# A change to a kernel

A Trainium2 kernel in Tile for eight cores. Each change is traced through the code before it is run; then its result is given, and at the end why.

## The inputs

From the reference program:

~~~python
D_MODEL = 2048
BATCH = 1
SEQ = 512
DEPTH = 1
CHUNK = 64
N_META = 16
QB = 128
N_BUCKETS = 32
MAX_DISTANCE = 128
A_HEADS = 8
A_HEAD_DIM = 128
KV_RANK = 256
IDX_HEADS = 16
IDX_DIM = 64
TOPK_MAX = 256
B_HEADS = 8
B_QK_DIM = 64
B_V_DIM = 128
A_WIDTH = A_HEADS * A_HEAD_DIM
B_WIDTH = B_HEADS * B_V_DIM
IN_SIZES = (A_WIDTH, KV_RANK, A_WIDTH, IDX_HEADS * IDX_DIM, IDX_DIM, IDX_HEADS,
            2 * B_HEADS * B_QK_DIM, 2 * B_HEADS * B_QK_DIM, B_WIDTH, B_WIDTH,
            D_MODEL, D_MODEL)
IN_WIDTH = (3 * A_WIDTH + KV_RANK + IDX_HEADS * IDX_DIM + IDX_DIM + IDX_HEADS
            - A_WIDTH + 4 * B_HEADS * B_QK_DIM + 2 * B_WIDTH + 2 * D_MODEL)
EPS = 1e-6
kernel_name = "chunk_causal_dsa_diffattn_gated_hybrid"
_drawn_inputs = setup_float32
def setup_float32(seed: int = 0) -> dict:
    key = jax.random.key(0)
    ks = jax.random.split(key, 18)
    f32 = jnp.float32
    nrm = lambda k, shape, s: jax.random.normal(k, shape, f32) * s
    L = DEPTH
    return {
        "x": nrm(ks[0], (BATCH, SEQ, D_MODEL), 1.0),
        "meta_tokens": nrm(ks[1], (N_META, D_MODEL), 1.0),
        "rel_bias": nrm(ks[2], (N_BUCKETS, A_HEADS + B_HEADS), 0.5),
        "pre_norm_w": 1.0 + nrm(ks[3], (L, D_MODEL), 0.02),
        "w_in": nrm(ks[4], (L, D_MODEL, IN_WIDTH), D_MODEL ** -0.5),
        "kv_norm_w": 1.0 + nrm(ks[5], (L, KV_RANK), 0.02),
        "w_uk": nrm(ks[6], (L, KV_RANK, A_HEADS, A_HEAD_DIM), KV_RANK ** -0.5),
        "w_uv": nrm(ks[7], (L, KV_RANK, A_HEADS, A_HEAD_DIM), KV_RANK ** -0.5),
        "idx_k_norm_w": 1.0 + nrm(ks[8], (L, IDX_DIM), 0.02),
        "idx_k_norm_b": nrm(ks[9], (L, IDX_DIM), 0.02),
        "diff_lambda": nrm(ks[10], (L, 4, B_QK_DIM), 0.1),
        "diff_subln_w": 1.0 + nrm(ks[11], (L, B_V_DIM), 0.02),
        "w_o_a": nrm(ks[12], (L, A_WIDTH, D_MODEL), A_WIDTH ** -0.5),
        "w_o_b": nrm(ks[13], (L, B_WIDTH, D_MODEL), B_WIDTH ** -0.5),
        "w_out": nrm(ks[14], (L, D_MODEL, D_MODEL), D_MODEL ** -0.5),
        "post_norm_w": 1.0 + nrm(ks[15], (L, D_MODEL), 0.02),
    }
def setup_float32(seed=0):
    import zlib
    import numpy as np
    out = dict(_drawn_inputs(seed))
    spreads = {}
    factors = {'kv_norm_w': 8.0,
     'idx_k_norm_w': 4.185,
     'idx_k_norm_b': 4.735,
     'diff_subln_w': 3.893,
     'post_norm_w': 3.881}
    for name, (base, spread) in spreads.items():
        noise = np.random.default_rng([zlib.crc32(name.encode()), seed]).standard_normal(out[name].shape)
        drawn = base * np.exp(spread * noise) if base else spread * noise
        out[name] = __import__('jax').numpy.asarray(drawn.astype(out[name].dtype))
    for name, factor in factors.items():
        out[name] = (out[name] * factor).astype(out[name].dtype)
    return out
def setup_inputs():
    return {k: jnp.asarray(v).astype(jnp.bfloat16) for k, v in setup_float32(0).items()}
~~~

## The kernel

This version passes the check below.

~~~python
import math
import numpy as np
import ml_dtypes
import concourse.bass as bass
from concourse import mybir
BF = mybir.dt.bfloat16
F16 = mybir.dt.float16
F32 = mybir.dt.float32
ACT = mybir.ActivationFunctionType
OP = mybir.AluOpType
GROUP = [list(range(8))]
EPS = 1e-6
NEG = -1e30
T = 528
MAX8 = (("core_a", "core_b", "hbm"))
def input_shard_spec():
    return {
        "x": (None, MAX8, None),
        "w_uk": (None, None, MAX8, None),
        "w_uv": (None, None, MAX8, None),
        "w_o_a": (None, None, MAX8),
        "w_o_b": (None, None, MAX8),
        "w_out": (None, None, MAX8),
        "post_norm_w": (None, MAX8),
    }
def _onehot():
    rel = np.arange(-527, 129)
    n = np.abs(rel)
    large = 8 + np.floor(np.log(np.maximum(n, 1) / 8.0) / math.log(16.0) * 8 + 1e-9).astype(int)
    b = np.where(rel > 0, 16, 0) + np.where(n < 8, n, np.minimum(large, 15))
    oh = np.zeros((32, 656), np.float32)
    oh[b, np.arange(656)] = 1.0
    return oh.astype(ml_dtypes.bfloat16)
def _rankmask():
    m = np.zeros((8, T), np.float32)
    for c in range(8):
        m[c, 80 + 64 * c:] = NEG
    return m
def kernel(tc, ins, outs):
    with tc.sbuf_pool(name="sb", bufs=1) as sb, tc.psum_pool(name="ps", bufs=1) as ps, tc.manual_schedule():
        _body(tc, ins, outs, sb, ps)
def _body(tc, ins, outs, sb, ps):
    nc = tc.nc
    x = ins["x"]
    w_in = ins["w_in"]
    ds = bass.ds
    pe, act, dve, pool = nc.tensor, nc.scalar, nc.vector, nc.gpsimd
    c_ident = nc.inline_tensor(np.eye(128, dtype=np.float32), "c_ident")
    c_onehot = nc.inline_tensor(_onehot(), "c_onehot")
    c_rmask = nc.inline_tensor(_rankmask(), "c_rmask")
    fd = nc.dram_tensor("fd", [128, 656], BF)
    fd2 = nc.dram_tensor("fd2", [128, 656], BF)
    def mm_ps(dt=F32):
        return ps.tile([128, 512 if dt == F32 else 1024], dt, tag="mm", bufs=3, name="mmps")
    def s_ps(dt=F32):
        return ps.tile([128, 1024], dt, tag="s", bufs=2, name="sps")
    def po_ps():
        return ps.tile([128, 512], F32, tag="po", bufs=1, name="pops")
    def rsq(dst, src, n, p0, p1, w=1):
        dve.tensor_scalar(dst, src, 1.0 / n, EPS, OP.mult, OP.add)
        pool.tensor_tensor(dst, dst, mhalf[p0:p1, 0:w], OP.pow)
    kto = sb.tile([128, 2, 64], F16, tag="w1", bufs=4, name="kto")
    kto2 = sb.tile([128, 2, 64], F16, name="kto2")
    own = sb.tile([80, 2048], BF, tag="w1", bufs=4, name="own")
    nc.sync.dma_start(out=own[0:64, :], in_=x[0])
    nc.sync.dma_start(out=own[64:80, :], in_=ins["meta_tokens"][:, :])
    idf = sb.tile([128, 128], F32, name="idf")
    act.dma_start(out=idf[:], in_=c_ident[:, :])
    gin = sb.tile([16, 128], BF, name="gin")
    act.dma_start(out=gin[:], in_=ins["pre_norm_w"][0].rearrange("(k p) -> k p", p=128))
    wr = w_in[0].rearrange("(k p) c -> p k c", p=128)
    w_ck = sb.tile([128, 16, 256], BF, tag="wo", bufs=1, name="w_ck")
    nc.sync.dma_start(out=w_ck[:], in_=wr[:, :, 1024:1280])
    w_iq = []
    for c in range(4):
        w = sb.tile([128, 4, 1104], BF, tag="w2", bufs=4, name="w_iq")
        nc.sync.dma_start(out=w[:], in_=wr[:, 4 * c:4 * c + 4, 2304:3408])
        w_iq.append(w)
        if c == 1:
            pid = nc.sync.partition_id()
            rbc = sb.tile([32, 2], BF, name="rbc")
            nc.sync.dma_start(out=rbc[:, 0:1], in_=ins["rel_bias"][:, ds(pid, 1)])
            nc.sync.dma_start(out=rbc[:, 1:2], in_=ins["rel_bias"][:, ds(pid + 8, 1)])
            oneh = sb.tile([32, 656], BF, name="oneh")
            nc.sync.dma_start(out=oneh[:], in_=c_onehot[:, :])
    def win_cols(base, width):
        return w_in[0, :, ds(base + pid * width, width)].rearrange("(k p) c -> p k c", p=128)
    def w1(base, nm):
        w = sb.tile([128, 16, 128], BF, tag="w1", bufs=4, name=nm)
        nc.sync.dma_start(out=w[:], in_=win_cols(base, 128))
        return w
    def w2(src, nm):
        w = sb.tile([128, 16, 256], BF, tag="w2", bufs=4, name=nm)
        nc.sync.dma_start(out=w[:], in_=src)
        return w
    w_kb = w1(4432, "w_kb")
    w_vb = sb.tile([128, 16, 128], BF, tag="w1", bufs=4, name="w_vb")
    rmask = sb.tile([64, T], F32, name="rmask")
    nc.sync.dma_start(out=rmask[:], in_=c_rmask[ds(pid, 1), :].broadcast_to([64, T]))
    scr = sb.tile([128, 8], F32, name="scr")
    dve.memset(scr[:], 0.0)
    act.activation(scr[:, 0:4], scr[:, 4:8], ACT.Exp)
    kvw = sb.tile([80, 256], BF, name="kvw")
    act.dma_start(out=kvw[:], in_=ins["kv_norm_w"][0].partition_broadcast(80))
    iknw = sb.tile([80, 64], BF, name="iknw")
    act.dma_start(out=iknw[:], in_=ins["idx_k_norm_w"][0].partition_broadcast(80))
    iknb = sb.tile([80, 64], BF, name="iknb")
    act.dma_start(out=iknb[:], in_=ins["idx_k_norm_b"][0].partition_broadcast(80))
    zeros = sb.tile([128, 512], F16, name="zeros")
    dve.memset(zeros[:], 0.0)
    onesf = sb.tile([80, 128], F32, name="onesf")
    dve.memset(onesf[:], 1.0)
    mhalf = sb.tile([128, 8], F32, name="mhalf")
    dve.memset(mhalf[:], -0.5)
    idb = sb.tile([128, 128], BF, name="idb")
    idh = sb.tile([128, 128], F16, name="idh")
    gT = sb.tile([128, 16], F32, name="gT")
    uT = sb.tile([128, 16, T], F16, tag="big", bufs=1, name="uT")
    uhl = sb.tile([128, 16, 2, 80], F16, name="uhl")
    hr64 = sb.tile([64, 8, 256], BF, name="hr64")
    KT = sb.tile([128, 4, T], F16, name="KT")
    SMr = sb.tile([64, 8, T], BF, name="SMr")
    def warm(n):
        for i in range(n):
            pe.matmul(pw_[:], zeros[:, 0:128], zeros[:], start=True, stop=True)
    with tc.collective(replica_groups=GROUP, shared_outs=[uT[:], hr64[:], KT[:], SMr[:]], sems=5) as cc:
        sem = cc.sems
        spq = s_ps()
        spk = s_ps()
        pck = spk[:, 0:512]
        pik = spk[:, 512:1024]
        pw_ = po_ps()
        for g in range(2):
            pe.matmul(spq[:, 512 * g:512 * g + 512], zeros[:, 0:128], zeros[:], start=True, stop=False, skip_group_check=True)
        warm(5)
        dve.tensor_copy(idb[:], idf[:])
        pg = mm_ps(BF)
        pe.transpose(pg[:, 0:16], gin[:], idb[0:16, 0:16])
        dve.tensor_copy(gT[:], pg[:, 0:16])
        sqj = sb.tile([80, 2048], BF, tag="t4", bufs=1, name="sqj")
        st_own = sb.tile([80, 2], F32, name="st_own")
        act.activation(sqj[:, 0:1152], own[:, 0:1152], ACT.Square, accum_out=st_own[:, 0:1])
        dve.tensor_tensor_reduce(sqj[:, 1152:2048], own[:, 1152:2048], own[:, 1152:2048], 1.0, 0.0, OP.mult, OP.add, st_own[:, 1:2])
        tmpf = sb.tile([128, 4, 320], F32, tag="t5", bufs=1, name="tmpf")
        tv = [tmpf[:, c, :].rearrange("p (k f) -> p k f", k=4) for c in range(4)]
        def t1(c):
            p = mm_ps(BF)
            for k in range(4):
                pe.transpose(p[:, 80 * k:80 * k + 80], own[:, 128 * (4 * c + k):128 * (4 * c + k) + 128], idb[0:80, 0:80])
            dve.tensor_tensor(tv[c], p[:, 0:320].rearrange("p (k f) -> p k f", k=4),
                              gT[:, 4 * c:4 * c + 4].unsqueeze(2).broadcast_to([128, 4, 80]), OP.mult)
        dve.tensor_tensor(st_own[:, 0:1], st_own[:, 0:1], st_own[:, 1:2], OP.add)
        rsq(st_own[:, 0:1], st_own[:, 0:1], 2048, 0, 80)
        t1(0)
        t1(1)
        diag = sb.tile([80, 80], F32, name="diag")
        dve.tensor_scalar(diag[:], idf[0:80, 0:80], st_own[:, 0:1], None, OP.mult)
        warm(3)
        pr = mm_ps()
        pe.matmul(pr[:, 0:80], onesf[:], diag[:], start=True, stop=True)
        t1(2)
        Rb = sb.tile([128, 80], F32, name="Rb")
        dve.tensor_copy(Rb[:], pr[:, 0:80])
        warm(2)
        def t2(c):
            dve.tensor_tensor(tv[c], tv[c], Rb[:].unsqueeze(1).broadcast_to([128, 4, 80]), OP.mult)
            act.copy(uhl[:, 4 * c:4 * c + 4, 0, :], tv[c])
        t2(0)
        t1(3)
        for c in range(1, 4):
            t2(c)
        for c in range(4):
            dve.tensor_tensor(uhl[:, 4 * c:4 * c + 4, 1, :], tv[c], uhl[:, 4 * c:4 * c + 4, 0, :], OP.subtract)
        dve.tensor_copy(idh[:], idf[:])
        act.copy(uT[:, :, 0:16], uhl[:, :, 0, 64:80])
        for h in range(2):
            inc = cc.remote_dma_broadcast_einops(uT[:, 8 * h:8 * h + 8, 16:T], uhl[:, 8 * h:8 * h + 8, 0, 0:64],
                                                 remote_sem=sem[0], repeat="R p k c -> S p k (R c)")
        cc.wait_inc(sem[0], 2 * inc, acquire=[uT[:, :, 16:T]])
        for hl in range(2):
            for k in range(16):
                pe.matmul(pck[0:80, 0:256], uhl[:, k, hl, :], w_ck[:, k, :], start=hl + k == 0, stop=hl + k == 16)
        st_c = sb.tile([80, 1], F32, name="st_c")
        jk = sb.tile([80, 256], F32, name="jk")
        act.activation(jk[:], pck[0:80, 0:256], ACT.Square, accum_out=st_c[:])
        rsq(st_c[:], st_c[:], 256, 0, 80)
        pk = sb.tile([80, 4, 128], F16, name="pk")
        dve.scalar_tensor_tensor(pk[:, 2:4, :].rearrange("p a b -> p (a b)"), pck[0:80, 0:256], st_c[:, 0:1], kvw[:], OP.mult, OP.mult)
        def send_keys(f0, i, src):
            p = mm_ps(F16)
            for f in range(2):
                pe.transpose(p[:, 80 * f:80 * f + 80], pk[:, f0 + f, :], idh[0:80, 0:80])
            pv = p[:, 0:160].rearrange("p (f c) -> p f c", f=2)
            dve.tensor_copy(src[:], pv[:, :, 0:64])
            act.copy(KT[:, f0:f0 + 2, 0:16], pv[:, :, 64:80])
            inc = cc.remote_dma_broadcast_einops(KT[:, f0:f0 + 2, 16:T], src[:], remote_sem=sem[i], repeat="R p f c -> S p f (R c)")
            cc.wait_inc(sem[i], inc, acquire=[KT[:, f0:f0 + 2, 16:T]])
        for c in range(4):
            for k in range(4):
                for hl in range(2):
                    pe.matmul(pik[0:80, 0:80], uhl[:, 4 * c + k, hl, :], w_iq[c][:, k, 1024:1104], start=c + k + hl == 0, stop=c + k + hl == 7)
            for R in range(8):
                for k in range(4):
                    pe.matmul(spq[:, 128 * R:128 * R + 128], w_iq[c][:, k, 128 * R:128 * R + 128],
                              uhl[:, 4 * c + k, :, 0:64], start=False, stop=c + k == 6, skip_group_check=True)
        iw2 = sb.tile([128, 8], F32, name="iw2")
        iwb = sb.tile([64, 8], F32, name="iwb")
        iwv = pik[0:64, 64:80].rearrange("p (j e h) -> p j e h", j=4, e=2)
        dve.tensor_copy(iw2[0:64, :].rearrange("p (j h) -> p j h", j=4), iwv[:, :, 0, :])
        mu = sb.tile([80, 2], F32, name="mu")
        ikc = sb.tile([80, 64], F32, name="ikc")
        dve.tensor_scalar(ikc[:], pik[0:80, 0:64], -1.0 / 64, None, OP.mult, OP.add, accum_out=mu[:, 0:1])
        dve.tensor_copy(iwb[:].rearrange("p (j h) -> p j h", j=4), iwv[:, :, 1, :])
        pi = mm_ps()
        pe.matmul(pi[64:128, 0:8], idf[0:64, 0:64], iwb[:], start=True, stop=True)
        dve.tensor_scalar(ikc[:], pik[0:80, 0:64], mu[:, 0:1], None, OP.add)
        act.activation(jk[:, 0:64], ikc[:], ACT.Square, accum_out=mu[:, 1:2])
        rsq(mu[:, 1:2], mu[:, 1:2], 64, 0, 80)
        dve.scalar_tensor_tensor(ikc[:], ikc[:], mu[:, 1:2], iknw[:], OP.mult, OP.mult)
        dve.tensor_tensor(ikc[:], ikc[:], iknb[:], OP.add)
        dve.tensor_copy(pk[:, 0, 0:64], ikc[:])
        dve.tensor_copy(pk[:, 0, 64:128], ikc[:])
        for e in range(2):
            dve.tensor_tensor(pk[:, 1, 64 * e:64 * e + 64], ikc[:], pk[:, 0, 0:64], OP.subtract)
        act.copy(iw2[64:128, :], pi[64:128, 0:8])
        rb2 = sb.tile([32, 2, 128], BF, name="rb2")
        dve.tensor_copy(rb2[:], rbc[:].unsqueeze(2).broadcast_to([32, 2, 128]))
        F = []
        for i, dr in ((1, fd), (0, fd2)):
            fsb = sb.tile([128, 656], BF, tag="fsb", bufs=2, name="fsb")
            for c0, c1 in ((0, 512), (512, 656)):
                pf = mm_ps()
                pe.matmul(pf[:, 0:c1 - c0], rb2[:, i, :], oneh[:, c0:c1], start=True, stop=True)
                act.copy(fsb[:, c0:c1], pf[:, 0:c1 - c0])
            nc.sync.dma_start(out=dr[:, :], in_=fsb[:])
            Ft = sb.tile([128, T], BF, name="F%d" % i)
            F.append(Ft)
        FB, FA = F
        send_keys(0, 2, kto)
        send_keys(2, 3, kto2)
        inc = cc.remote_dma_broadcast_einops(hr64[:], own[0:64, :].rearrange("p (s c) -> p s c", s=8),
                                             remote_sem=sem[1], rearrange="R p S c -> S p R c")
        cc.wait_inc(sem[1], inc, acquire=[hr64[:]])
        iqr = sb.tile([128, 8, 2, 64], F16, name="iqr")
        for g in range(2):
            pq = spq[:, 512 * g:512 * g + 512].rearrange("p (r h q) -> p r h q", r=4, h=2)
            iql = sb.tile([128, 4, 64], F32, tag="iql", bufs=2, name="iql")
            act.copy(iql[:], pq[:, :, 1, :])
            dve.tensor_tensor(iql[:], pq[:, :, 0, :], iql[:], OP.add)
            act.copy(iqr[:, 4 * g:4 * g + 4, 0, :], iql[:])
            dve.tensor_tensor(iqr[:, 4 * g:4 * g + 4, 1, :], iql[:], iqr[:, 4 * g:4 * g + 4, 0, :], OP.subtract)
        w_qb = sb.tile([128, 16, 128], BF, tag="w1", bufs=4, name="w_qb")
        w_zb = sb.tile([128, 16, 128], BF, tag="w1", bufs=4, name="w_zb")
        nc.sync.dma_start(out=w_qb[:], in_=win_cols(3408, 128))
        nc.sync.dma_start(out=w_vb[:], in_=win_cols(5456, 128))
        lp = sb.tile([128, 4, 64], BF, name="lp")
        nc.sync.dma_start(out=lp[:], in_=ins["diff_lambda"][0].partition_broadcast(128))
        slw = sb.tile([128, 128], BF, name="slw")
        nc.sync.dma_start(out=slw[:], in_=ins["diff_subln_w"][0].partition_broadcast(128))
        wuk = sb.tile([128, 2, 128], BF, name="wuk")
        nc.sync.dma_start(out=wuk[:], in_=ins["w_uk"][0, :, 0, :].rearrange("(k p) c -> p k c", p=128))
        wuv = sb.tile([128, 2, 128], BF, name="wuv")
        nc.sync.dma_start(out=wuv[:], in_=ins["w_uv"][0, :, 0, :].rearrange("(k p) c -> p k c", p=128))
        nc.sync.dma_start(out=w_zb[:], in_=win_cols(6480, 128))
        nc.sync.dma_start(out=FB[:], in_=bass.AP(tensor=fd, offset=127, ap=[[655, 128], [1, T]]))
        nc.sync.dma_start(out=FA[:], in_=bass.AP(tensor=fd2, offset=127, ap=[[655, 128], [1, T]]))
        w_gb = w2(win_cols(9552, 256), "w_gb")
        w_qa = w1(0, "w_qa")
        w_ga = w2(win_cols(7504, 256), "w_ga")
        w_za = w1(1280, "w_za")
        w_o = sb.tile([128, 16, 256], BF, tag="w2", bufs=4, name="w_o")
        nc.sync.dma_start(out=w_o[:, 0:8, :], in_=ins["w_o_b"][0].rearrange("(k p) c -> p k c", p=128))
        nc.sync.dma_start(out=w_o[:, 8:16, :], in_=ins["w_o_a"][0].rearrange("(k p) c -> p k c", p=128))
        w_ou = w2(ins["w_out"][0].rearrange("(k p) c -> p k c", p=128), "w_ou")
        pw = sb.tile([128, 256], BF, name="pw")
        nc.sync.dma_start(out=pw[:], in_=ins["post_norm_w"][0].partition_broadcast(128))
        hres = sb.tile([128, 4, 256], BF, name="hres")
        for e in range(2):
            nc.sync.dma_start(out=hres[64 * e:64 * e + 64, :, :], in_=hr64[:].rearrange("p (t e) c -> p t e c", e=2)[:, :, e, :])
        qb = sb.tile([128, 512], F16, name="qb")
        kb = sb.tile([128, T], F16, name="kb")
        vb = sb.tile([128, 5, 128], F16, name="vb")
        qa = sb.tile([128, 512], F16, name="qa")
        ka = sb.tile([128, T], F16, name="ka")
        va = sb.tile([128, 5, 128], F16, name="va")
        szb = sb.tile([128, 4, 128], F16, name="szb")
        sza = sb.tile([128, 4, 128], F16, name="sza")
        sgb = sb.tile([128, 2, 512], F16, name="sgb")
        sga = sb.tile([128, 2, 512], F16, name="sga")
        def colmm(w, done):
            p = mm_ps()
            for q in range(4):
                for k in range(4 * q, 4 * q + 4):
                    pe.matmul(p[:], w[:, k, :], uT[:, k, 16:T], start=k == 0, stop=k == 15)
                if q == 3:
                    done(p)
                yield
        def tokmm(w, done):
            p = mm_ps()
            for s in range(4):
                for k in range(16):
                    pe.matmul(p[:, 128 * s:128 * s + 128], uT[:, k, 16 + 128 * s:144 + 128 * s], w[:, k, :], start=k == 0, stop=k == 15)
                if s == 3:
                    done(p)
                yield
        def scaled(dst, sc_):
            return lambda p: act.activation(dst, p[:], ACT.Copy, scale=sc_)
        def meta_mm(fn, dst, M):
            p = mm_ps()
            for k in range(16):
                fn(p, k)
            act.copy(dst, p[0:M, 0:16] if M == 128 else p[0:16, 0:128])
        def silu2(sz):
            def done(p):
                th = sb.tile([128, 512], F16, tag="th", bufs=2, name="th")
                act.activation(th[:], p[:], ACT.Tanh, scale=0.5)
                dve.scalar_tensor_tensor(sz[:].rearrange("p t d -> p (t d)"), th[:], 1.0, p[:], OP.add, OP.mult)
            return done
        def sig(g, m):
            def done(p):
                act.activation(g[:, m, :], p[:], ACT.Tanh, scale=0.5)
                dve.tensor_scalar(g[:, m, :], g[:, m, :], 0.5, 0.5, OP.mult, OP.add)
            return done
        def kvA():
            p = s_ps()
            for n in range(2):
                for k in range(2):
                    pe.matmul(p[:, 512 * n:512 * n + 264], wuk[:, k, :], KT[:, 2 + k, 264 * n:264 * n + 264], start=k == 0, stop=k == 1)
            act.copy(ka[:].rearrange("p (n f) -> p n f", n=2), p[:].rearrange("p (n f) -> p n f", n=2)[:, :, 0:264])
            p = mm_ps()
            p0 = mm_ps()
            for k in range(2):
                pe.matmul(p0[0:16, 0:128], KT[:, 2 + k, 0:16], wuv[:, k, :], start=k == 0, stop=k == 1)
            for s in range(4):
                for k in range(2):
                    pe.matmul(p[:, 128 * s:128 * s + 128], KT[:, 2 + k, 16 + 128 * s:144 + 128 * s], wuv[:, k, :], start=k == 0, stop=k == 1)
            act.activation(va[:, 1:5, :].rearrange("p a b -> p (a b)"), p[:], ACT.Copy, scale=0.5)
            act.activation(va[0:16, 0, :], p0[0:16, 0:128], ACT.Copy, scale=0.5)
        def chain():
            yield from colmm(w_kb, lambda p: act.copy(kb[:, 16:T], p[:]))
            meta_mm(lambda p, k: pe.matmul(p[:, 0:16], w_kb[:, k, :], uT[:, k, 0:16], start=k == 0, stop=k == 15), kb[:, 0:16], 128)
            yield
            yield from colmm(w_qb, scaled(qb[:], 0.125))
            yield from tokmm(w_vb, lambda p: act.copy(vb[:, 1:5, :].rearrange("p a b -> p (a b)"), p[:]))
            meta_mm(lambda p, k: pe.matmul(p[0:16, 0:128], uT[:, k, 0:16], w_vb[:, k, :], start=k == 0, stop=k == 15), vb[0:16, 0, :], 16)
            yield
            yield from tokmm(w_zb, silu2(szb))
            yield from colmm(w_gb[:, :, 0:128], sig(sgb, 0))
            yield from colmm(w_qa, scaled(qa[:], 128.0 ** -0.5))
            yield from tokmm(w_za, silu2(sza))
            yield from colmm(w_gb[:, :, 128:256], sig(sgb, 1))
            yield from colmm(w_ga[:, :, 0:128], sig(sga, 0))
            yield from colmm(w_ga[:, :, 128:256], sig(sga, 1))
        it = chain()
        def f(n):
            for _ in range(n):
                next(it, None)
        acc = sb.tile([128, T], F32, name="acc")
        for j in range(4):
            sp = [s_ps(), s_ps()]
            for hp in range(2):
                for n in range(2):
                    for a, b in ((0, 0), (1, 0), (0, 1)):
                        for e in range(2):
                            pe.matmul(sp[hp][64 * e:64 * e + 64, 512 * n:512 * n + 264],
                                      iqr[64 * hp:64 * hp + 64, 2 * j + e, a, :],
                                      KT[64 * hp:64 * hp + 64, b, 264 * n:264 * n + 264],
                                      start=(a, b) == (0, 0), stop=(a, b) == (0, 1), skip_group_check=True)
            for hp in range(2):
                rl = sb.tile([128, T], F32, tag="L", bufs=4, name="rl")
                act.activation(rl[:].rearrange("p (n f) -> p n f", n=2),
                               sp[hp][:].rearrange("p (n f) -> p n f", n=2)[:, :, 0:264], ACT.Relu)
                h = 2 * j + hp
                if h == 0:
                    dve.tensor_scalar(acc[:], rl[:], iw2[:, 0:1], None, OP.mult)
                else:
                    dve.scalar_tensor_tensor(acc[:], rl[:], iw2[:, h:h + 1], acc[:], OP.mult, OP.add)
            f((0, 2, 2, 1)[j])
        lj = sb.tile([128, 64], F32, name="lj")
        ls = sb.tile([128, 4], F32, name="ls")
        dve.tensor_tensor_reduce(lj[:], lp[:, 0, :], lp[:, 1, :], 1.0, 0.0, OP.mult, OP.add, ls[:, 0:1])
        dve.tensor_tensor_reduce(lj[:], lp[:, 2, :], lp[:, 3, :], 1.0, 0.0, OP.mult, OP.add, ls[:, 1:2])
        act.activation(ls[:, 2:4], ls[:, 0:2], ACT.Exp)
        fold = sb.tile([128, 64], F32, name="fold")
        dve.tensor_tensor(fold[:], idf[:, 0:64], idf[:, 64:128], OP.add)
        dve.memset(FB[0:64, 464:528], NEG)
        f(1)
        pfold = s_ps()
        for n in range(2):
            pe.matmul(pfold[0:64, 512 * n:512 * n + 264], fold[:], acc[:, 264 * n:264 * n + 264], start=True, stop=True)
        sc = sb.tile([64, T], F32, name="sc")
        stk = sb.tile([64, 8], F32, name="stk")
        pfv = pfold[0:64, :].rearrange("p (n f) -> p n f", n=2)[:, :, 0:264]
        scv = sc[:].rearrange("p (n f) -> p n f", n=2)
        dve.tensor_scalar(scv, pfv, 1.0, None, OP.mult, OP.min, accum_out=stk[:, 0:1])
        dve.tensor_tensor_reduce(sc[:], sc[:], rmask[:], 1.0, -3e38, OP.add, OP.max, stk[:, 1:2])
        dve.tensor_tensor(stk[:, 2:3], stk[:, 1:2], stk[:, 0:1], OP.subtract)
        dve.tensor_scalar(stk[:, 2:3], stk[:, 2:3], 1e-20, None, OP.max)
        dve.reciprocal(stk[:, 2:3], stk[:, 2:3])
        dve.tensor_scalar(sc[:], sc[:], stk[:, 0:1], stk[:, 2:3], OP.subtract, OP.mult)
        NST = 18
        tt = stk[:, 3:4]
        cnt = stk[:, 4:5]
        dve.memset(tt, 0.5)
        scj = sb.tile([64, T], BF, name="scj")
        state = [0]
        def count():
            dve.tensor_scalar(scj[:], sc[:], tt, None, OP.is_ge, OP.add, accum_out=cnt)
        def step(n=1):
            for _ in range(n):
                i = state[0]
                if i >= NST:
                    return
                st = 2.0 ** -(i + 2)
                dve.tensor_scalar(cnt, cnt, 131.5, 2 * st, OP.is_ge, OP.mult)
                dve.scalar_tensor_tensor(tt, cnt, -st, tt, OP.add, OP.add)
                if i < NST - 1:
                    count()
                state[0] = i + 1
        count()
        nlam = sb.tile([128, 1], F32, name="nlam")
        dve.tensor_tensor(nlam[:], ls[:, 3:4], ls[:, 2:3], OP.subtract)
        dve.tensor_scalar(nlam[:], nlam[:], -0.2, None, OP.add)
        def pieces(t):
            w = 144 + 128 * t
            return [(0, w)] if w <= 512 else [(0, 264), (264, 264)]
        def soft(sps, t, Fs):
            w = 144 + 128 * t
            st = sb.tile([128, 4], F32, tag="smst", bufs=6, name="smst")
            L = sb.tile([128, T], F32, tag="L", bufs=4, name="L")
            f0 = 384 - 128 * t
            if w <= 512:
                o, i0, i1 = L[:, 0:w], sps[:, 0:w], Fs[:, f0:f0 + w]
            else:
                o = L[:].rearrange("p (n f) -> p n f", n=2)
                i0 = sps[:].rearrange("p (n f) -> p n f", n=2)[:, :, 0:264]
                i1 = Fs[:].rearrange("p (n f) -> p n f", n=2)
            dve.tensor_tensor_reduce(o, i0, i1, -1.0, 3e38, OP.add, OP.min, st[:, 0:1])
            P = sb.tile([128, T], F16, tag="P", bufs=4, name="P")
            act.activation(P[:, 0:w], L[:, 0:w], ACT.Exp, bias=st[:, 0:1], scale=-1.0, accum_out=st[:, 1:2])
            return P, st
        def pt_mm(P, t):
            pt = mm_ps(F16)
            pe.transpose(pt[0:16, 0:128], P[:, 0:16], idh[:])
            for s in range(t + 1):
                pe.transpose(pt[:, 128 + 128 * s:256 + 128 * s], P[:, 16 + 128 * s:144 + 128 * s], idh[:])
            PT = sb.tile([128, 640], F16, tag="PT", bufs=3, name="PT")
            act.copy(PT[0:16, 0:128], pt[0:16, 0:128])
            act.copy(PT[:, 128:256 + 128 * t], pt[:, 128:256 + 128 * t])
            return PT
        def pv_mm(PT, t, V, po):
            for s in range(-1, t + 1):
                kp = 16 if s < 0 else 128
                pe.matmul(po[:, 128 * t:128 * t + 128], PT[0:kp, 128 + 128 * s:256 + 128 * s], V[0:kp, s + 1, :],
                          start=s < 0, stop=s == t, skip_group_check=True)
        def b_scores(t):
            sps = [s_ps(), s_ps()]
            for n, (c0, cw) in enumerate(pieces(t)):
                for i in range(2):
                    pe.matmul(sps[i][:, 512 * n:512 * n + cw], qb[64 * i:64 * i + 64, 128 * t:128 * t + 128], kb[64 * i:64 * i + 64, c0:c0 + cw],
                              start=True, stop=True)
            return sps
        pob = po_ps()
        f(4)
        sps = b_scores(0)
        f(3)
        for t in range(4):
            w = 144 + 128 * t
            step()
            P1, s1 = soft(sps[0], t, FB)
            step()
            P2, s2 = soft(sps[1], t, FB)
            step()
            if t < 3:
                sps = b_scores(t + 1)
            dve.reciprocal(s1[:, 2:3], s1[:, 1:2])
            dve.tensor_scalar(P1[:, 0:w], P1[:, 0:w], s1[:, 2:3], None, OP.mult)
            dve.reciprocal(s2[:, 2:3], s2[:, 1:2])
            dve.tensor_tensor(s2[:, 3:4], s2[:, 2:3], nlam[:], OP.mult)
            step()
            dve.scalar_tensor_tensor(P1[:, 0:w], P2[:, 0:w], s2[:, 3:4], P1[:, 0:w], OP.mult, OP.add)
            f(2)
            PT = pt_mm(P1, t)
            f(2)
            pv_mm(PT, t, vb, pob)
        step(NST)
        dve.tensor_scalar(tt, tt, -(2.0 ** -(NST + 1)), None, OP.add)
        SM = sb.tile([64, T], BF, name="SM")
        dve.tensor_scalar(SM[:], sc[:], tt, NEG, OP.is_lt, OP.mult)
        inc = cc.remote_dma_broadcast_einops(SMr[:], SM[:], remote_sem=sem[4], repeat="R p f -> S p R f")
        cc.wait_inc(sem[4], inc, acquire=[SMr[:]])
    gbr = sb.tile([128, 8, 512], BF, name="gbr")
    gar_t = sb.tile([128, 2, 8, 256], BF, tag="wo", bufs=1, name="gar")
    gar = [gar_t[:, h, :, :] for h in range(2)]
    mixr = [sb.tile([128, 16, 256], BF, name="mixr%d" % h) for h in range(2)]
    gated = [sb.tile([128, 512], BF, name="gated%d" % i) for i in range(2)]
    gT_ = [sb.tile([128, 512], BF, name="gT%d" % i) for i in range(2)]
    def gate_T(i, t0, t1):
        p = mm_ps(BF)
        for t in range(t0, t1):
            pe.transpose(p[:, 128 * t:128 * t + 128], gated[i][:, 128 * t:128 * t + 128], idb[:])
        act.copy(gT_[i][:, 128 * t0:128 * t1], p[:, 128 * t0:128 * t1])
    with tc.collective(replica_groups=GROUP, shared_outs=[gbr[:], gar_t[:], mixr[0][:], mixr[1][:]], sems=5) as cc:
        sem = cc.sems
        kvA()
        sq4 = sb.tile([128, 4], F32, name="sq4")
        oj = sb.tile([128, 512], BF, name="oj")
        for t in range(4):
            act.activation(oj[:, 128 * t:128 * t + 128], pob[:, 128 * t:128 * t + 128], ACT.Square, accum_out=sq4[:, t:t + 1])
        rsq(sq4[:], sq4[:], 128, 0, 128, 4)
        szw = sb.tile([128, 4, 128], F16, name="szw")
        dve.tensor_tensor(szw[:], szb[:], slw[:].unsqueeze(1).broadcast_to([128, 4, 128]), OP.mult)
        dve.tensor_scalar(szw[:], szw[:], 0.4, None, OP.mult)
        for t in range(4):
            dve.scalar_tensor_tensor(gated[0][:, 128 * t:128 * t + 128], pob[:, 128 * t:128 * t + 128], sq4[:, t:t + 1], szw[:, t, :], OP.mult, OP.mult)
        f(3)
        gate_T(0, 0, 4)
        inc = cc.remote_dma_broadcast_einops(gbr[:], gT_[0][:], remote_sem=sem[0], repeat="R p f -> S p R f")
        cc.wait_inc(sem[0], inc, acquire=[gbr[:]])
        f(1)
        poa = po_ps()
        def a_scores(t):
            sp = s_ps()
            for n, (c0, cw) in enumerate(pieces(t)):
                pe.matmul(sp[:, 512 * n:512 * n + cw], qa[:, 128 * t:128 * t + 128], ka[:, c0:c0 + cw], start=True, stop=False, skip_group_check=True)
                for e in range(2):
                    pe.matmul(sp[64 * e:64 * e + 64, 512 * n:512 * n + cw], idb[0:64, 0:64], SMr[:, 2 * t + e, c0:c0 + cw],
                              start=False, stop=e == 1, skip_group_check=True)
            P, st = soft(sp, t, FA)
            dve.reciprocal(st[:, 2:3], st[:, 1:2])
            return P, st
        def a_gate(t, st):
            dve.scalar_tensor_tensor(gated[1][:, 128 * t:128 * t + 128], poa[:, 128 * t:128 * t + 128], st[:, 2:3], sza[:, t, :], OP.mult, OP.mult)
        def a_send(h):
            gate_T(1, 2 * h, 2 * h + 2)
            inc = cc.remote_dma_broadcast_einops(gar[h], gT_[1][:, 256 * h:256 * h + 256], remote_sem=sem[1 + h], repeat="R p f -> S p R f")
            cc.wait_inc(sem[1 + h], inc, acquire=[gar[h]])
        mb = sb.tile([128, 2, 512], F32, tag="t5", bufs=1, name="mb")
        def y_b(m):
            p = mm_ps()
            for k in range(8):
                pe.matmul(p[:], w_o[:, k, 128 * m:128 * m + 128], gbr[:, k, :], start=k == 0, stop=k == 7)
            dve.tensor_tensor(mb[:, m, :], p[:], sgb[:, m, :], OP.mult)
        mix = [sb.tile([128, 2, 256], BF, name="mix%d" % h) for h in range(2)]
        def y_a(h):
            c = slice(256 * h, 256 * h + 256)
            for m in range(2):
                p = mm_ps()
                for k in range(8):
                    pe.matmul(p[:, 0:256], w_o[:, 8 + k, 128 * m:128 * m + 128], gar[h][:, k, :], start=k == 0, stop=k == 7)
                ma = sb.tile([128, 256], F32, tag="ma", bufs=2, name="ma")
                dve.tensor_tensor(ma[:], p[:, 0:256], sga[:, m, c], OP.mult)
                dve.tensor_tensor(mix[h][:, m, :], mb[:, m, c], ma[:], OP.add)
            inc = cc.remote_dma_broadcast_einops(mixr[h][:], mix[h][:], remote_sem=sem[3 + h], repeat="R p m c -> S p (R m) c")
            cc.wait_inc(sem[3 + h], inc, acquire=[mixr[h][:]])
        A0 = a_scores(0)
        A1 = a_scores(1)
        f(1)
        PT0 = pt_mm(A0[0], 0)
        f(1)
        pv_mm(PT0, 0, va, poa)
        a_gate(0, A0[1])
        A2 = a_scores(2)
        PT1 = pt_mm(A1[0], 1)
        f(1)
        pv_mm(PT1, 1, va, poa)
        a_gate(1, A1[1])
        A3 = a_scores(3)
        PT2 = pt_mm(A2[0], 2)
        f(1)
        a_send(0)
        pv_mm(PT2, 2, va, poa)
        a_gate(2, A2[1])
        PT3 = pt_mm(A3[0], 3)
        f(4)
        pv_mm(PT3, 3, va, poa)
        a_gate(3, A3[1])
        y_b(0)
        a_send(1)
        f(100)
        y_b(1)
        y_a(0)
        y_a(1)
    sto = [sb.tile([128, 1], F32, name="sto%d" % t) for t in range(4)]
    osb = sb.tile([128, 4, 256], F32, tag="t4", bufs=1, name="osb")
    str_ = [sb.tile([128, 8, 1], F32, name="str%d" % t) for t in range(4)]
    fin = sb.tile([128, 4, 256], BF, name="fin")
    finr_t = sb.tile([128, 4, 2048], BF, tag="big", bufs=1, name="finr")
    finr = [finr_t[:, t, :] for t in range(4)]
    rso = sb.tile([128, 4], F32, name="rso")
    with tc.collective(replica_groups=GROUP, shared_outs=[a[:] for a in str_] + [finr_t[:]], sems=8) as cc:
        sem = cc.sems
        def out_mm(t):
            p = mm_ps()
            for k in range(16):
                pe.matmul(p[:, 0:256], mixr[t // 2][:, k, 128 * (t % 2):128 * (t % 2) + 128], w_ou[:, k, :], start=k == 0, stop=k == 15)
            j = sb.tile([128, 256], F32, tag="oj2", bufs=2, name="oj2")
            act.activation(j[:], p[:, 0:256], ACT.Square, accum_out=sto[t][:])
            dve.tensor_tensor(osb[:, t, :], p[:, 0:256], pw[:], OP.mult)
            inc = cc.remote_dma_broadcast_einops(str_[t][:], sto[t][:], remote_sem=sem[t], repeat="R p f -> S p R f")
            cc.wait_inc(sem[t], inc, acquire=[str_[t][:]])
        def finish(t):
            dve.tensor_reduce(rso[:, t:t + 1], str_[t][:].rearrange("p r f -> p f r"), mybir.AxisListType.X, OP.add)
            rsq(rso[:, t:t + 1], rso[:, t:t + 1], 2048, 0, 128)
            dve.scalar_tensor_tensor(fin[:, t, :], osb[:, t, :], rso[:, t:t + 1], hres[:, t, :], OP.mult, OP.add)
            inc = cc.remote_dma_broadcast_einops(finr[t], fin[:, t, :], remote_sem=sem[4 + t], repeat="R p c -> S p (R c)")
            cc.wait_inc(sem[4 + t], inc, acquire=[finr[t]])
            nc.sync.dma_start(out=outs[0][0, 128 * t:128 * t + 128, :], in_=finr[t])
        out_mm(0)
        out_mm(1)
        finish(0)
        out_mm(2)
        finish(1)
        out_mm(3)
        finish(2)
        finish(3)
~~~

## The check

Each version is built for the chip and then run in the instruction-level simulator with its race detector on. The run must end, and the outputs must be finite and agree with the reference within bounds. A version can fail by a data race, a semaphore race, a deadlock, NaN or inf, wrong values, a read of memory that it has not written, or a refusal by the build. The simulator fills memory that was never written with NaN and refuses most reads of bytes that still belong to an earlier tile. Tile gives a tile its slot at its first write; tiles of one tag take their slots in the order in which the code first writes them, while other ready work may be reordered; a deadlock over slots is found when the kernel is built.

## Change 1, to the kernel above

~~~diff
--- before.py
+++ after.py
@@ -3,6 +3,7 @@
 import ml_dtypes
 import concourse.bass as bass
 from concourse import mybir
+from concourse.replica_groups import PhysicalAddress, get_dma_mask_from_physical, logical_to_physical_core_id
 BF = mybir.dt.bfloat16
 F16 = mybir.dt.float16
 F32 = mybir.dt.float32
@@ -61,7 +62,7 @@
         pool.tensor_tensor(dst, dst, mhalf[p0:p1, 0:w], OP.pow)
     kto = sb.tile([128, 2, 64], F16, tag="w1", bufs=4, name="kto")
     kto2 = sb.tile([128, 2, 64], F16, name="kto2")
-    own = sb.tile([80, 2048], BF, tag="w1", bufs=4, name="own")
+    own = sb.tile([80, 2048], BF, tag="t4", bufs=1, name="own")
     nc.sync.dma_start(out=own[0:64, :], in_=x[0])
     nc.sync.dma_start(out=own[64:80, :], in_=ins["meta_tokens"][:, :])
     idf = sb.tile([128, 128], F32, name="idf")
@@ -95,6 +96,7 @@
         return w
     w_kb = w1(4432, "w_kb")
     w_vb = sb.tile([128, 16, 128], BF, tag="w1", bufs=4, name="w_vb")
+    w_zb = sb.tile([128, 16, 128], BF, tag="w1", bufs=4, name="w_zb")
     rmask = sb.tile([64, T], F32, name="rmask")
     nc.sync.dma_start(out=rmask[:], in_=c_rmask[ds(pid, 1), :].broadcast_to([64, T]))
     scr = sb.tile([128, 8], F32, name="scr")
@@ -127,8 +129,7 @@
         sem = cc.sems
         spq = s_ps()
         spk = s_ps()
-        pck = spk[:, 0:512]
-        pik = spk[:, 512:1024]
+        pik = spk[:, 0:512]
         pw_ = po_ps()
         for g in range(2):
             pe.matmul(spq[:, 512 * g:512 * g + 512], zeros[:, 0:128], zeros[:], start=True, stop=False, skip_group_check=True)
@@ -137,10 +138,11 @@
         pg = mm_ps(BF)
         pe.transpose(pg[:, 0:16], gin[:], idb[0:16, 0:16])
         dve.tensor_copy(gT[:], pg[:, 0:16])
-        sqj = sb.tile([80, 2048], BF, tag="t4", bufs=1, name="sqj")
+        sqa = sb.tile([80, 1056], BF, tag="L", bufs=4, name="sqa")
+        sqb = sb.tile([80, 992], BF, tag="L", bufs=4, name="sqb")
         st_own = sb.tile([80, 2], F32, name="st_own")
-        act.activation(sqj[:, 0:1152], own[:, 0:1152], ACT.Square, accum_out=st_own[:, 0:1])
-        dve.tensor_tensor_reduce(sqj[:, 1152:2048], own[:, 1152:2048], own[:, 1152:2048], 1.0, 0.0, OP.mult, OP.add, st_own[:, 1:2])
+        act.activation(sqa[:], own[:, 0:1056], ACT.Square, accum_out=st_own[:, 0:1])
+        dve.tensor_tensor_reduce(sqb[:], own[:, 1056:2048], own[:, 1056:2048], 1.0, 0.0, OP.mult, OP.add, st_own[:, 1:2])
         tmpf = sb.tile([128, 4, 320], F32, tag="t5", bufs=1, name="tmpf")
         tv = [tmpf[:, c, :].rearrange("p (k f) -> p k f", k=4) for c in range(4)]
         def t1(c):
@@ -177,6 +179,7 @@
             inc = cc.remote_dma_broadcast_einops(uT[:, 8 * h:8 * h + 8, 16:T], uhl[:, 8 * h:8 * h + 8, 0, 0:64],
                                                  remote_sem=sem[0], repeat="R p k c -> S p k (R c)")
         cc.wait_inc(sem[0], 2 * inc, acquire=[uT[:, :, 16:T]])
+        pck = mm_ps()
         for hl in range(2):
             for k in range(16):
                 pe.matmul(pck[0:80, 0:256], uhl[:, k, hl, :], w_ck[:, k, :], start=hl + k == 0, stop=hl + k == 16)
@@ -250,9 +253,11 @@
             act.copy(iqr[:, 4 * g:4 * g + 4, 0, :], iql[:])
             dve.tensor_tensor(iqr[:, 4 * g:4 * g + 4, 1, :], iql[:], iqr[:, 4 * g:4 * g + 4, 0, :], OP.subtract)
         w_qb = sb.tile([128, 16, 128], BF, tag="w1", bufs=4, name="w_qb")
-        w_zb = sb.tile([128, 16, 128], BF, tag="w1", bufs=4, name="w_zb")
         nc.sync.dma_start(out=w_qb[:], in_=win_cols(3408, 128))
+        nc.sync.dma_start(out=FB[:], in_=bass.AP(tensor=fd, offset=127, ap=[[655, 128], [1, T]]))
+        nc.sync.dma_start(out=FA[:], in_=bass.AP(tensor=fd2, offset=127, ap=[[655, 128], [1, T]]))
         nc.sync.dma_start(out=w_vb[:], in_=win_cols(5456, 128))
+        nc.sync.dma_start(out=w_zb[:], in_=win_cols(6480, 128))
         lp = sb.tile([128, 4, 64], BF, name="lp")
         nc.sync.dma_start(out=lp[:], in_=ins["diff_lambda"][0].partition_broadcast(128))
         slw = sb.tile([128, 128], BF, name="slw")
@@ -261,13 +266,10 @@
         nc.sync.dma_start(out=wuk[:], in_=ins["w_uk"][0, :, 0, :].rearrange("(k p) c -> p k c", p=128))
         wuv = sb.tile([128, 2, 128], BF, name="wuv")
         nc.sync.dma_start(out=wuv[:], in_=ins["w_uv"][0, :, 0, :].rearrange("(k p) c -> p k c", p=128))
-        nc.sync.dma_start(out=w_zb[:], in_=win_cols(6480, 128))
-        nc.sync.dma_start(out=FB[:], in_=bass.AP(tensor=fd, offset=127, ap=[[655, 128], [1, T]]))
-        nc.sync.dma_start(out=FA[:], in_=bass.AP(tensor=fd2, offset=127, ap=[[655, 128], [1, T]]))
+        w_qa = w1(0, "w_qa")
         w_gb = w2(win_cols(9552, 256), "w_gb")
-        w_qa = w1(0, "w_qa")
+        w_za = w1(1280, "w_za")
         w_ga = w2(win_cols(7504, 256), "w_ga")
-        w_za = w1(1280, "w_za")
         w_o = sb.tile([128, 16, 256], BF, tag="w2", bufs=4, name="w_o")
         nc.sync.dma_start(out=w_o[:, 0:8, :], in_=ins["w_o_b"][0].rearrange("(k p) c -> p k c", p=128))
         nc.sync.dma_start(out=w_o[:, 8:16, :], in_=ins["w_o_a"][0].rearrange("(k p) c -> p k c", p=128))
@@ -345,9 +347,9 @@
             meta_mm(lambda p, k: pe.matmul(p[0:16, 0:128], uT[:, k, 0:16], w_vb[:, k, :], start=k == 0, stop=k == 15), vb[0:16, 0, :], 16)
             yield
             yield from tokmm(w_zb, silu2(szb))
-            yield from colmm(w_gb[:, :, 0:128], sig(sgb, 0))
             yield from colmm(w_qa, scaled(qa[:], 128.0 ** -0.5))
             yield from tokmm(w_za, silu2(sza))
+            yield from colmm(w_gb[:, :, 0:128], sig(sgb, 0))
             yield from colmm(w_gb[:, :, 128:256], sig(sgb, 1))
             yield from colmm(w_ga[:, :, 0:128], sig(sga, 0))
             yield from colmm(w_ga[:, :, 128:256], sig(sga, 1))
@@ -375,7 +377,7 @@
                     dve.tensor_scalar(acc[:], rl[:], iw2[:, 0:1], None, OP.mult)
                 else:
                     dve.scalar_tensor_tensor(acc[:], rl[:], iw2[:, h:h + 1], acc[:], OP.mult, OP.add)
-            f((0, 2, 2, 1)[j])
+            f((0, 1, 1, 1)[j])
         lj = sb.tile([128, 64], F32, name="lj")
         ls = sb.tile([128, 4], F32, name="ls")
         dve.tensor_tensor_reduce(lj[:], lp[:, 0, :], lp[:, 1, :], 1.0, 0.0, OP.mult, OP.add, ls[:, 0:1])
@@ -384,7 +386,7 @@
         fold = sb.tile([128, 64], F32, name="fold")
         dve.tensor_tensor(fold[:], idf[:, 0:64], idf[:, 64:128], OP.add)
         dve.memset(FB[0:64, 464:528], NEG)
-        f(1)
+        f(2)
         pfold = s_ps()
         for n in range(2):
             pe.matmul(pfold[0:64, 512 * n:512 * n + 264], fold[:], acc[:, 264 * n:264 * n + 264], start=True, stop=True)
@@ -471,6 +473,7 @@
             step()
             P2, s2 = soft(sps[1], t, FB)
             step()
+            f(1)
             if t < 3:
                 sps = b_scores(t + 1)
             dve.reciprocal(s1[:, 2:3], s1[:, 1:2])
@@ -500,7 +503,10 @@
         for t in range(t0, t1):
             pe.transpose(p[:, 128 * t:128 * t + 128], gated[i][:, 128 * t:128 * t + 128], idb[:])
         act.copy(gT_[i][:, 128 * t0:128 * t1], p[:, 128 * t0:128 * t1])
-    with tc.collective(replica_groups=GROUP, shared_outs=[gbr[:], gar_t[:], mixr[0][:], mixr[1][:]], sems=5) as cc:
+    sto = [sb.tile([128, 1], F32, name="sto%d" % t) for t in range(4)]
+    str_ = [sb.tile([128, 8, 1], F32, name="str%d" % t) for t in range(4)]
+    finr = [sb.tile([128, 2048], BF, tag="w1", bufs=4, name="finr") for t in range(4)]
+    with tc.collective(replica_groups=GROUP, shared_outs=[gbr[:], gar_t[:], mixr[0][:], mixr[1][:]] + [a[:] for a in str_ + finr], sems=13) as cc:
         sem = cc.sems
         kvA()
         sq4 = sb.tile([128, 4], F32, name="sq4")
@@ -581,15 +587,9 @@
         y_b(1)
         y_a(0)
         y_a(1)
-    sto = [sb.tile([128, 1], F32, name="sto%d" % t) for t in range(4)]
-    osb = sb.tile([128, 4, 256], F32, tag="t4", bufs=1, name="osb")
-    str_ = [sb.tile([128, 8, 1], F32, name="str%d" % t) for t in range(4)]
-    fin = sb.tile([128, 4, 256], BF, name="fin")
-    finr_t = sb.tile([128, 4, 2048], BF, tag="big", bufs=1, name="finr")
-    finr = [finr_t[:, t, :] for t in range(4)]
-    rso = sb.tile([128, 4], F32, name="rso")
-    with tc.collective(replica_groups=GROUP, shared_outs=[a[:] for a in str_] + [finr_t[:]], sems=8) as cc:
-        sem = cc.sems
+        osb = sb.tile([128, 4, 256], F32, tag="t4", bufs=1, name="osb")
+        fin = sb.tile([128, 4, 256], BF, name="fin")
+        rso = sb.tile([128, 4], F32, name="rso")
         def out_mm(t):
             p = mm_ps()
             for k in range(16):
@@ -597,15 +597,28 @@
             j = sb.tile([128, 256], F32, tag="oj2", bufs=2, name="oj2")
             act.activation(j[:], p[:, 0:256], ACT.Square, accum_out=sto[t][:])
             dve.tensor_tensor(osb[:, t, :], p[:, 0:256], pw[:], OP.mult)
-            inc = cc.remote_dma_broadcast_einops(str_[t][:], sto[t][:], remote_sem=sem[t], repeat="R p f -> S p R f")
-            cc.wait_inc(sem[t], inc, acquire=[str_[t][:]])
+            inc = cc.remote_dma_broadcast_einops(str_[t][:], sto[t][:], remote_sem=sem[5 + t], repeat="R p f -> S p R f")
+            cc.wait_inc(sem[5 + t], inc, acquire=[str_[t][:]])
+        def to_rank0(t):
+            for arm in tc.SwitchCoreId([mybir.EngineType.Pool, mybir.EngineType.SP], n=256):
+                rank = arm.logical % 8
+                base = arm.logical - rank
+                root = logical_to_physical_core_id(base, arm.node_id_4)
+                me = logical_to_physical_core_id(arm.logical, arm.node_id_4)
+                if rank == 0:
+                    n = sum(bin(get_dma_mask_from_physical(logical_to_physical_core_id(base + q, arm.node_id_4), root)).count("1") for q in range(1, 8))
+                    cc.wait_inc(sem[9 + t], n, acquire=[finr[t][:]])
+                    nc.sync.dma_start(out=outs[0][0, 128 * t:128 * t + 128, :], in_=finr[t][:])
+                else:
+                    pa = PhysicalAddress.from_phys(root, node_id=arm.node_id_4)
+                    cc.remote_dma(finr[t][:, 256 * rank:256 * rank + 256], fin[:, t, :], remote_sem=sem[9 + t],
+                                  pid=pa.pnc, routing_id=pa.rid, dma_engine_mask=get_dma_mask_from_physical(me, root))
         def finish(t):
             dve.tensor_reduce(rso[:, t:t + 1], str_[t][:].rearrange("p r f -> p f r"), mybir.AxisListType.X, OP.add)
             rsq(rso[:, t:t + 1], rso[:, t:t + 1], 2048, 0, 128)
             dve.scalar_tensor_tensor(fin[:, t, :], osb[:, t, :], rso[:, t:t + 1], hres[:, t, :], OP.mult, OP.add)
-            inc = cc.remote_dma_broadcast_einops(finr[t], fin[:, t, :], remote_sem=sem[4 + t], repeat="R p c -> S p (R c)")
-            cc.wait_inc(sem[4 + t], inc, acquire=[finr[t]])
-            nc.sync.dma_start(out=outs[0][0, 128 * t:128 * t + 128, :], in_=finr[t])
+            act.copy(finr[t][:, 0:256], fin[:, t, :])
+            to_rank0(t)
         out_mm(0)
         out_mm(1)
         finish(0)
~~~

### Trace

1. Hunks in order.
 - Import of `PhysicalAddress`, `get_dma_mask_from_physical`, `logical_to_physical_core_id`.
 - `own` moves from tag `w1` to `t4`. `w_zb` is declared earlier.
 - `pik` becomes `spk[:, 0:512]`; `pck` becomes an `mm` bank.
 - `sqj` becomes `sqa`/`sqb` in tag `L`, split at 1056.
 - The SP queue becomes `w_qb, FB, FA, w_vb, w_zb, lp, slw, wuk, wuv, w_qa, w_gb, w_za, w_ga`.
 - In `chain()`, the first `w_gb` half goes behind `w_za`. The `f` counts become (0,1,1,1), then `f(2)`, plus `f(1)` per `t`.
 - Collectives two and three merge: 13 semaphores, four `finr` tiles in `w1`, `str_` shared.
 - `finish` copies its own columns into `finr[t]`; `to_rank0` gathers on rank 0 and only there stores to `outs`.

2. `own` and `sqa`/`sqb`. `own` is 2048 × 2 = 4096 B; its `t4` partner `osb` is 4 × 256 × 4 = 4096 B, first written in `out_mm(0)`, after the `hr64` send, the last read of `own`. `sqa` is 2112 B and `sqb` 1984 B; `L` is 528 × 4 = 2112 B. 1056 + 992 = 2048, so the sum of squares is complete. `L` order is sqa, sqb, rl, rl, and both scratch tiles are dead after their own instruction. SBUF does not grow: `big` stays at `uT`'s size, `w1` stays at 4096 B.

3. `pck`. Does the new bank disturb a group? Banks: mm 3, s 2 × 2, po 1, in all 8. `pck` starts at hl+k==0 and stops only at hl=1, k=15, alone in its bank. `pik` starts at c=k=hl=0 and stops at 3+3+1=7; the unwritten half of `spk` has no reader. `pck` is released by `act.activation(jk...)` and the DVE write of `pk[:, 2:4]`, neither of which needs a later `mm` tile. Nothing is left open here.

4. `w1` slots, by first write: w_kb 0, kto 1 (in `send_keys(0)`), w_qb 2, w_vb 3. Then w_zb needs a release (kto), w_qa needs w_kb, w_za needs w_qb. Can SP block on w_zb in a cycle? `lp` sits behind w_zb on SP, and DVE's `lj` needs `lp`. w_kb is released by the `meta_mm` matmuls. Steps: w_kb 1–4, meta 5; f gives 0, 1, 2, 3, then `f(2)` gives 4, 5. Step 5 on PE comes before `pfold`. Its `mm` tile reuses a bank already emptied in `send_keys`, and it does not wait for `act.copy(kb...)`, which follows the `Exp` on ACT. The Relus and acc updates that PE needs for j=3 stand before `lj` on their queues. So PE reaches step 5 without `lp`, and w_zb loads into kto's slot, then `lp`. The chain is acyclic.

5. `FB`/`FA` now precede w_zb on SP, so their loads do not wait for its slot. Is the read of `fd` ordered with its write? Both are DMAs on SP, and the Trainium skill's DMA page says two DMAs on one queue are not ordered without the completion semaphore. Tile tracks read-after-write per tensor; both name `fd`, so the wait is generated whatever stands between them.

6. w_za behind w_qb: steps 6–9 are w_qb, all run by `f(4)`. What those steps need (uT, w_qb, `mm` banks) is not behind w_za on SP. w_qa waits for w_kb's release at step 5, which stands before them on PE.

7. Chain readiness. Steps: vb 10–13, meta 14, zb 15–18, qa 19–22, za 23–26, gb 27–34, ga 35–42.
 - After `f(3)`: 12. t=0: `f(1)` 13, then 15 before `pt_mm`, 17 before `pv_mm`; `vb` is complete at 14. `qb` and `kb` were ready at 9 for `b_scores(0)`.
 - t=1 ends at 22, t=2 at 27, t=3 at 32.
 - Second collective: `f(3)` 35, `f(1)` 36, then 37, 38, 39, 40, and `f(4)` ends at 42. `szb` (18), `qa` (22), `sza` (26), `sgb` (30/34) and `sga` (42) all precede their readers.

8. `mm` slots with an open chain tile. The ga1 tile opens at step 39 and closes at 42. Between come PT2, `gate_T(1,0,2)`, PT3: four tiles, three banks. Does PT3 wait for the open one? Tile allocates from a free pool; PT2's bank is emptied by the two `act.copy` into `PT`, which wait for nothing later. PT3 takes that bank. No cycle.

9. `finr` in `w1` as shared output of the second collective. Peers may write once the receiver declares it ready, so are the four slots free at entry? All `w1` readers must have ended: kto's send, w_kb 5, w_qb 9, w_vb 14, w_zb 18, w_qa 22, w_za 26. Entry comes at step 32. Only w_gb and w_ga remain, and those are `w2`. Even with gb first, w_za would have ended at 30, also before 32. Size 2048 × 2 = 4096 B fits. Receive slots therefore do not wait on an instruction inside the collective that needs peers.

10. `to_rank0`. Writers of rank 0's `finr[t]`: ACT on columns 0:256, rank q on 256q:256q+256, q = 1..7; that is 0:2048, disjoint and complete. `sem[9 + t]`, t=0..3, gives 9–12, inside 13; sem 0–4 serve gates and mix, 5–8 `str_`. Each has one purpose, so a wait cannot be met by another t. n sums bits of `get_dma_mask_from_physical(q, root)`, and each sender uses that mask with `(me, root)`: same argument order. That each masked engine adds one agrees with the Trainium skill's DMA page, where each participating engine posts +1; `remote_dma`'s body is not printed.

11. Is ACT's copy ordered before the output DMA? `nc.sync.dma_start(... in_=finr[t][:])` reads bytes written by `act.copy(finr[t][:, 0:256], ...)`, a tracked dependency, and `acquire=[finr[t][:]]` covers the remote columns. `fin[:, t, :]` is written once per t, so the senders' reads have no later overwrite.

12. Can waiting for peers cycle? Rank 0 may stall SP or Pool in t=0's arm. Peers' sends for t=0 need `str_[0]`, whose broadcasts were all issued in `out_mm(0)`, before any arm. Rank 0's later broadcasts serve t ≥ 1 or `out_mm(2)`, which no peer needs for t=0. For t=3 all `out_mm` precede. Closed by the order `out_mm(0), out_mm(1), finish(0), ...`.

13. Only rank 0 writes `outs[0]`. Previously every core did. Whether the comparison reads rank 0 alone is not in the printed lines; the explicit design of a root gather points that way. Rows 128t..128t+127 and all columns are written there.

14. Weighing. Every slot, bank and count closes. The riskiest new access is the remote write into rank 0's `finr`, closed by its listing in `shared_outs` together with w1's last reader at step 26. What remains is the unprinted `SwitchCoreId`/`remote_dma` behaviour and the outputs of ranks 1–7. The forecast is a pass; failing that, unwritten output on the other ranks.

Verdict before the run: it passes the check (chance of passing: 76 in 100).

### Result

The version passed the check.

## Why change 1 passed

A near version read memory that it had not written, or went out of bounds:

~~~text
concourse.bass_interp.WorkerFailure: Worker process crashed during simulation: 2 (exit code 1), 3 (exit code 1)
Worker 2 raised RuntimeError: Attempt to read data for sbuf tensor finr_1215 (id: 144) accessed memory that's potentially conflicting with
- w_vb_130 (line 98, id: 19)
(The other workers' errors are in this exception's `raised`, and on stderr.)
~~~

From that version to this one:

~~~diff
--- before.py
+++ after.py
@@ -601,5 +601,5 @@
             cc.wait_inc(sem[5 + t], inc, acquire=[str_[t][:]])
         def to_rank0(t):
-            for arm in tc.SwitchCoreId([mybir.EngineType.Pool], n=256):
+            for arm in tc.SwitchCoreId([mybir.EngineType.Pool, mybir.EngineType.SP], n=256):
                 rank = arm.logical % 8
                 base = arm.logical - rank
@@ -609,4 +609,5 @@
                     n = sum(bin(get_dma_mask_from_physical(logical_to_physical_core_id(base + q, arm.node_id_4), root)).count("1") for q in range(1, 8))
                     cc.wait_inc(sem[9 + t], n, acquire=[finr[t][:]])
+                    nc.sync.dma_start(out=outs[0][0, 128 * t:128 * t + 128, :], in_=finr[t][:])
                 else:
                     pa = PhysicalAddress.from_phys(root, node_id=arm.node_id_4)
@@ -619,5 +620,4 @@
             act.copy(finr[t][:, 0:256], fin[:, t, :])
             to_rank0(t)
-            nc.sync.dma_start(out=outs[0][0, 128 * t:128 * t + 128, :], in_=finr[t][:])
         out_mm(0)
         out_mm(1)
~~~

The riskiest place is the output store on ranks 1 to 7. In `to_rank0` those ranks only send; before it, in `finish`, `act.copy(finr[t][:, 0:256], fin[:, t, :])` fills their first 256 columns, and nothing on them ever writes columns 256 to 2047 of `finr[t]`. What keeps this right is that `nc.sync.dma_start(out=outs[0][0, 128 * t:128 * t + 128, :], in_=finr[t][:])` stands under `if rank == 0:`, beside `cc.wait_inc(sem[9 + t], n, acquire=[finr[t][:]])`, with SP added to the switch.

The near version issued that store after `to_rank0(t)`, on every core. Its message shows workers 2 and 3 crashing, and worker 2 reading `finr` while bytes still belonged to `w_vb`, a tile of the same tag `w1`. The message names no columns; by the code only 256 to 2047 are unwritten there. The rule, from the message and the check's text, is that most reads of bytes still owned by an earlier tile are refused, this read of `finr` among them.

On rank 0 the columns are complete: its own copy gives 0:256 and ranks 1 to 7 give 256 each, 2048 in all. The wait declaration executes nothing itself; the store in the same arm reads the acquired buffer, so it waits for that arm's count.

On a chip. No chip run of this version is shown, and a pass in the simulator leaves that open.

The trace in hindsight. The forecast was right. Steps 10 and 13 decided it: full columns on rank 0, and the store only there.

Step 12 says "Rank 0 may stall SP or Pool in t=0's arm". Pool is not held: the `wait_inc` only declares a count, and the SP store waits for it. The no-cycle finding stands.

Step 8 says of PT2's bank "PT3 takes that bank". Before PT3, `gate_T(1, 0, 2)` also takes a bank; two of the three banks remain beside the open one, and which of them PT3 gets is not shown. Its conclusion is unaffected.

Step 10 leaned on the unprinted `remote_dma` body and step 13 on which core's output is compared; the pass settles both for the check. Step 9 covers slot release by readers, not whether every column is written before the store.

To carry over. When an all-to-all broadcast into a reused slot becomes a gather to one core, check on every other core that no remaining read covers columns that only the root receives.
